# A change to a kernel

A Trainium2 kernel in raw Bass. Each change is traced through the code before it is run; then its result is given, and at the end why.

## The inputs

From the reference program:

~~~python
D_MODEL = 1024
BATCH = 1
SEQ = 256
DEPTH = 1
MOBA_HEADS = 8
MOBA_HEAD_DIM = 64
MOBA_WIDTH = MOBA_HEADS * MOBA_HEAD_DIM
MOBA_BLOCK = 256
MOBA_TOPK = 3
MOBA_QCHUNK = 16
HGRN_HEADS = 4
HGRN_EXPAND = 128
HGRN_HEAD_DIM = 128
HGRN_WIDTH = HGRN_HEADS * HGRN_EXPAND
HGRN_CHUNK = 64
IN_SIZES = (MOBA_WIDTH, MOBA_WIDTH, MOBA_WIDTH,
            HGRN_WIDTH, HGRN_WIDTH, HGRN_WIDTH, HGRN_WIDTH,
            D_MODEL, D_MODEL)
IN_COLS = sum(IN_SIZES)
PEER_HEADS = 8
PEER_NKEYS = 128
PEER_EXPERTS = PEER_NKEYS * PEER_NKEYS
PEER_KEY_DIM = 128
PEER_HALF = PEER_KEY_DIM // 2
PEER_TOPK = 16
PEER_TOKEN_CHUNK = 512
DEEPNORM_ALPHA = (2.0 * DEPTH) ** 0.25
DEEPNORM_BETA = (8.0 * DEPTH) ** -0.25
LN_EPS = 1e-5
RMS_EPS = 1e-6
kernel_name = "hybrid_moba_hgrn2_peer_deepnorm_adaln"
F32 = jnp.float32
_drawn_inputs = setup_inputs
def setup_inputs(seed: int = 0) -> dict:
    key = jax.random.key(seed)
    ks = jax.random.split(key, 20)
    D, L = D_MODEL, DEPTH
    n = jax.random.normal
    return {
        'x': n(ks[0], (BATCH, SEQ, D), F32),
        'c': n(ks[1], (BATCH, D), F32),
        'w_ada': n(ks[2], (L, D, 6 * D), F32) * (0.5 * D ** -0.5),
        'b_ada': n(ks[3], (L, 6 * D), F32) * 0.01,
        'w_in': n(ks[4], (L, D, IN_COLS), F32) * D ** -0.5,
        'w_branch_a': n(ks[5], (L, MOBA_WIDTH, D), F32) * (MOBA_WIDTH ** -0.5 * DEEPNORM_BETA),
        'w_branch_b': n(ks[6], (L, HGRN_WIDTH, D), F32) * (HGRN_WIDTH ** -0.5 * DEEPNORM_BETA),
        'w_out': n(ks[7], (L, D, D), F32) * (D ** -0.5 * DEEPNORM_BETA),
        'hgrn_lb': 1.0 + 0.1 * n(ks[8], (L + 1, HGRN_WIDTH), F32),
        'hgrn_norm_g': 1.0 + 0.01 * n(ks[9], (L, HGRN_WIDTH), F32),
        'ln1_g': 1.0 + 0.01 * n(ks[10], (L, D), F32),
        'ln1_b': 0.01 * n(ks[11], (L, D), F32),
        'peer_wq': n(ks[12], (L, D, PEER_HEADS * PEER_KEY_DIM), F32) * D ** -0.5,
        'peer_subkeys': n(ks[13], (L, PEER_HEADS, 2, PEER_NKEYS, PEER_HALF), F32) * PEER_HALF ** -0.5,
        'peer_u': n(ks[14], (L, PEER_EXPERTS, D), F32) * D ** -0.5,
        'peer_v': n(ks[15], (L, PEER_EXPERTS, D), F32) * DEEPNORM_BETA,
        'ln2_g': 1.0 + 0.01 * n(ks[16], (L, D), F32),
        'ln2_b': 0.01 * n(ks[17], (L, D), F32),
    }
def setup_inputs(seed=0):
    import zlib
    import numpy as np
    out = dict(_drawn_inputs(seed))
    spreads = {}
    factors = {'b_ada': 5.304,
     'hgrn_lb': 23.841,
     'hgrn_norm_g': 200.0,
     'ln1_g': 66.909,
     'ln1_b': 66.349,
     'ln2_g': 194.414,
     'ln2_b': 188.271,
     'w_branch_a': 2.78}
    for name, (base, spread) in spreads.items():
        noise = np.random.default_rng([zlib.crc32(name.encode()), seed]).standard_normal(out[name].shape)
        drawn = base * np.exp(spread * noise) if base else spread * noise
        out[name] = __import__('jax').numpy.asarray(drawn.astype(out[name].dtype))
    for name, factor in factors.items():
        out[name] = (out[name] * factor).astype(out[name].dtype)
    return out
~~~

## The kernel

This version passes the check below. Parts that the changes do not touch are left out, as marked.

~~~python
from contextlib import ExitStack
import concourse.bass as bass
from concourse import mybir
P = 128
F32 = mybir.dt.float32
F32R = mybir.dt.float32r
U32 = mybir.dt.uint32
I32 = mybir.dt.int32
ALU = mybir.AluOpType
ACT = mybir.ActivationFunctionType
AX = mybir.AxisListType.X
T = 256
TT = T // P
D = 1024
KC = D // P
# ... lines 16 to 20 left out
NK = 128
PH = 8
TOPK = 16
# ... lines 24 to 32 left out
NG = NK // 2
RING = 4
FIRST = 6
FW = 256 * FIRST
# ... lines 37 to 56 stand in the diff
    return sum(1 for p in OH_AT if p // 2 <= g)
# ... lines 58 to 64 stand in the diff
    return m + 1 if m < ADDED else m
def used(b, h=1):
    return 2 * (b - FIRST) + h + 1
def evac_count(b):
    mine = b in DVE_EVAC
    return sum(1 for x in range(b + 1) if (x in DVE_EVAC) == mine)
def ada_at(b):
# ... lines 72 to 78 left out
    assert first >= ADA_TILES
    return out
def layer(nc, xT_d, x_d, c_d, ada1_d, ada3_d, w_ada_d, b_cols_d, b_ada_d, w1_d, ws_d, lb_d, norm_g_d, ln1_g_d, ln1_b_d, ln1_cols_d,
          keys_d, u_d, v_d, u_rows_d, ln2_g_d, ln2_b_d, x1_d, gates_d, out_d):
    with ExitStack() as ctx:
        base = nc.sbuf_base + (-nc.sbuf_base) % 64
        def sb(name, at, shape, dt=F32):
            return nc.alloc_sbuf_tensor_at(name, [P] + list(shape), dt, offset=base + 4 * at)
        def sem(name):
            return ctx.enter_context(nc.semaphore(name))
        raw = sb("raw", 0, [RING, 1024])
        w_hi = sb("w_hi", 4096, [RING, 1024], F32R)
        w_lo = sb("w_lo", 8192, [RING, 1024], F32R)
        a_hi = sb("a_hi", 12288, [KC, T], F32R)
        a_lo = sb("a_lo", 14336, [KC, T], F32R)
        SM, AR = 16384, 17344
        small_at = [SM]
        def small(name, n, dt=F32):
            at = small_at[0]
            small_at[0] += -(-n // 8) * 8
            assert small_at[0] <= AR
            return sb(name, at, [n], dt)
        ident = small("ident", P)
        iota = small("iota", P)
        c_col = small("c_col", KC)
        c_sig = small("c_sig", KC)
        sc_col = small("sc_col", KC)
        ones_col = small("ones_col", 1)
        ones_pp = small("ones_pp", P)
        token = small("token", 1)
        lb_raw = small("lb_raw", 2 * HG)
        lb_max = small("lb_max", HG)
        lb_e = small("lb_e", 2 * HG)
        lb_col = small("lb_col", HG)
        om_lb = small("om_lb", HG)
        mod1 = small("mod1", 2 * KC)
        b_cols = small("b_cols", 2 * KC)
        mod2 = small("mod2", 2 * KC)
        mod2_sum = small("mod2_sum", 2 * KC)
        decay = small("decay", HG * NCH)
        rmax = small("rmax", 2 * TT)
        rsum = small("rsum", 2 * TT)
        rinv = small("rinv", 2 * TT)
        sumsq = small("sumsq", TT * HG)
        rms = small("rms", TT * HG)
        rms_i = small("rms_i", TT * HG)
        ln_cols = small("ln_cols", 4 * KC)
        sb_cols = small("sb_cols", KC)
        warm = small("warm", 1)
        bn = small("bn", TT * 4 * 6)
        mv = small("mv", TT * 2)
        std = small("std", TT)
        rstd = small("rstd", TT)
        shift1 = small("shift1", 1)
# ... lines 133 to 139 stand in the diff
        raw1 = [sb(f"raw1_{s}", AR + 11264 + FW * s, [FW]) for s in range(CHUNK_SLOTS)]
        hi1 = [sb(f"hi1_{s}", AR + 3072 + FW * s, [FW], F32R) for s in range(2)]
        lo1 = [sb(f"lo1_{s}", AR + (6144, 32768)[s], [FW], F32R) for s in range(2)]
        ada1 = [sb(f"ada1_{s}", AR + (0, 8192, 19456)[s], [2, D]) for s in range(CHUNK_SLOTS)]
# ... lines 144 to 168 left out
        sc_row = sb("sc_row", AR + 26624, [D])
        x_nat = sb("x_nat", AR + 12800, [TT, D])
# ... lines 171 to 177 left out
        gt1 = sb("gt1", AR + 10240, [D])
# ... lines 179 to 181 left out
        x1 = sb("x1", AR + 8192, [TT, D])
        h2f = sb("h2f", AR + 20480, [KC, T])
        qpT = sb("qpT", AR + 20480, [PH, T])
        keys = sb("keys", AR + 27648, [PH, 2 * NK])
        R0 = AR + 32768
        s_cut = sb("s_cut", R0 + 256, [2, NK])
        cand = sb("cand", R0 + 512, [TOPK, TOPK])
        c_cut = sb("c_cut", R0 + 768, [TOPK * TOPK])
        top_i = sb("top_i", R0 + 1024, [4, 2, TOPK], U32)
        pos = sb("pos", R0 + 1152, [4, TOPK], U32)
        posf = sb("posf", R0 + 1216, [8, TOPK])
        top_v = sb("top_v", R0 + 1536, [2, TOPK])
# ... lines 194 to 220 stand in the diff
        ln2_b = sb("ln2_b", E0 + 4096, [D])
        z2 = sb("z2", E0 + 5120, [TT, D])
# ... lines 223 to 233 stand in the diff
            bank = pv[0] if t == 1 and k in (2, 3) else px[2 * t + k // 4]
            return bank[:, (k % 4) * P:(k % 4 + 1) * P]
        def acc_bank(b):
            return p1[b] if b < FIRST else pw[b % 2]
        iota_p = pv[0][:, 0:P]
        top_b = pv[0][:, P:P + TOPK]
        top_f = pv[0][:, P + TOPK:P + 9 * TOPK].rearrange("p (x k) -> p x k", k=TOPK)
        pos2 = pv[0][:, P + 9 * TOPK:P + 17 * TOPK].bitcast(U32)
        raw_landed = [sem(f"raw_landed{s}") for s in range(RING)]
# ... lines 243 to 290 left out
        score_done, score_used = sem("score_done"), sem("score_used")
        best_ready, gate_exp, gate_ready = sem("best_ready"), sem("gate_exp"), sem("gate_ready")
        zero_ready, zero_landed = sem("zero_ready"), sem("zero_landed")
# ... lines 294 to 302 stand in the diff
        wsplit_hi, wsplit_lo = sem("wsplit_hi"), sem("wsplit_lo")
        end_landed, y_done = sem("end_landed"), sem("y_done")
        x1_back = sem("x1_back")
# ... lines 306 to 308 left out
        block = ctx.enter_context(nc.Block())
# ... lines 310 to 317 left out
        def _(sp):
            def load_piece(m):
                if m - RING == ADDED:
                    sp.wait_ge(hi_ready, ADDED + 1)
                elif m >= RING:
                    sp.wait_ge(lo_ready, lo_count(m - RING))
                sp.dma_start(raw[:, m % RING], piece_src(m)).then_inc(raw_landed[m % RING], 16)
# ... lines 325 to 363 left out
            for b in range(FIRST + 2, NA):
# ... lines 365 to 374 left out
                if b == WQ:
                    sp.wait_ge(keys_cleared, 1)
                    for half in range(2):
                        q = slice(half * DH, (half + 1) * DH)
                        sp.dma_start(keys[q, :, half * NK:(half + 1) * NK], keys_d[q]).then_inc(keys_landed, 16)
            def load_gates(n):
                if n >= 2:
                    sp.wait_ge(w_gated, G_ROWS * (n - 1))
# ... lines 383 to 385 left out
            for m in range(UP, VP + NK):
                if m == UP + 2 * INDEX_AFTER + 6:
                    sp.wait_ge(sp_named, 1)
                    sp.wait_ge(gate_ready, 2 * TT)
                    for k in range(QUADS):
                        q = slice(k * NS, (k + 1) * NS)
                        sp.dma_start(sp_idx[q, :], sp_place[T1:P, q]).then_inc(sp_landed, 16)
                        sp.dma_start(sp_gate[q, :], gate[1][T1:P, :, :].rearrange("p h k -> p (h k)")[:, q]).then_inc(sp_landed, 16)
                if m == VP:
                    sp.wait_ge(scattered, 16 * PH * TOPK)
                    sp.wait_ge(oh_used, OH)
# ... lines 397 to 402 left out
                if GT2_LOAD <= r < GT2_LOAD + 4 * KC and (r - GT2_LOAD) % 4 == 0:
                    k = (r - GT2_LOAD) // 4
                    if k == 0:
                        sp.wait_ge(piece_used, VP + GT2_ROW)
                    if k >= 2:
                        sp.wait_ge(gt2_summed, k - 1)
                    sp.dma_start(ada2[k % 2][:, :], w_ada_d[k * P:(k + 1) * P, 3 * D:4 * D]).then_inc(ada2_landed[k % 2], 16)
# ... lines 410 to 419 left out
        def _(pool):
            n = [0]
            def link(ins):
                n[0] += 1
                ins.then_inc(pool_chain, 1)
                pool.wait_ge(pool_chain, n[0])
            def split_lo(m):
                pool.wait_ge(hi_ready, m + 1)
                nc.gpsimd.tensor_tensor(w_lo[:, m % RING], raw[:, m % RING], w_hi[:, m % RING].bitcast(F32), ALU.subtract) \
# ... lines 429 to 432 left out
            link(nc.gpsimd.memset(ident[:, :], 0.0))
            nc.gpsimd.affine_select(out=ident[:, :], in_=ident[:, :], compare_op=ALU.not_equal, fill=1.0,
                                    base=0, pattern=[[-1, P]], channel_multiplier=1).then_inc(consts, 1)
            link(nc.gpsimd.iota(dist[:, 0:P].bitcast(I32), pattern=[[-1, P]], base=0, channel_multiplier=1))
            link(nc.gpsimd.iota(dist[:, P:3 * P].bitcast(I32), pattern=[[-1, 2 * P]], base=P, channel_multiplier=1))
            link(nc.gpsimd.tensor_copy(dist[:, :], dist[:, :].bitcast(I32)))
            link(nc.gpsimd.affine_select(out=dist[:, 0:P], in_=dist[:, 0:P], compare_op=ALU.is_ge, fill=FAR,
                                         base=0, pattern=[[-1, P]], channel_multiplier=1))
            nc.gpsimd.affine_select(out=dist[:, P:3 * P], in_=dist[:, P:3 * P], compare_op=ALU.is_ge, fill=FAR,
                                    base=P, pattern=[[-1, 2 * P]], channel_multiplier=1).then_inc(consts, 1)
            link(nc.gpsimd.iota(token[:, :].bitcast(I32), pattern=[[0, 1]], base=0, channel_multiplier=1))
            nc.gpsimd.tensor_copy(token[:, :], token[:, :].bitcast(I32))
            link(nc.gpsimd.iota(iota[:, :].bitcast(I32), pattern=[[1, P]], base=0, channel_multiplier=0))
            nc.gpsimd.tensor_copy(iota[:, :], iota[:, :].bitcast(I32)).then_inc(consts, 1)
# ... lines 447 to 450 left out
            table = gates_d.rearrange("(n i f) o -> n i (f o)", i=P, n=ZERO_DMAS)
            def clear(first, last):
                for n in range(first, last):
                    pool.wait_ge(lo_ready, 4 + 46 * n // ZERO_DMAS)
                    pool.dma_start(table[n].rearrange("i (a f) -> i a f", f=ZERO),
                                   zero[:, :].unsqueeze(1).broadcast_to([P, NK * P // ZERO // ZERO_DMAS, ZERO])) \
# ... lines 457 to 460 left out
            nc.gpsimd.affine_select(out=aT[:, :, :, :].rearrange("p a h t -> p (a h) t"),
                                    in_=aT[:, :, :, :].rearrange("p a h t -> p (a h) t"),
                                    compare_op=ALU.is_ge, fill=0.0, base=0,
# ... lines 464 to 469 left out
            pool.dma_start(w_lo[:, ADDED % RING], piece_src(ADDED), accum_op=ALU.add).then_inc(lo_added, 16)
# ... lines 471 to 478 left out
            for h in range(PH):
                if h % 4 == 0:
                    pool.wait_ge(gate_ready, h // 4 + 1)
                if h:
                    pool.wait_ge(scattered, 16 * TOPK * h)
                for k in range(TOPK):
# ... lines 485 to 506 stand in the diff
            pool.dma_start(ln1_g[:, :], ln1_g_d.partition_broadcast(P)).then_inc(x1_back, 16)
            pool.dma_start(ln1_b[:, :], ln1_b_d.partition_broadcast(P)).then_inc(x1_back, 16)
            pool.dma_start(gt2_b[:, :], b_ada_d[0:1, 5 * D:6 * D].rearrange("a n -> (a n)").partition_broadcast(P)) \
                .then_inc(gt2_bias_landed, 16)
            pool.dma_start(ln2_g[:, :], ln2_g_d.partition_broadcast(P)).then_inc(end_landed, 16)
            pool.dma_start(ln2_b[:, :], ln2_b_d.partition_broadcast(P)).then_inc(end_landed, 16)
# ... lines 513 to 520 stand in the diff
                q = slice(half * 512, (half + 1) * 512)
                pool.wait_ge(zn_ready, half + 1)
                nc.gpsimd.tensor_tensor(z2[:, 0, q], z2[:, 0, q], ln2_g[:, q], ALU.mult).then_inc(z2_scaled, 1)
                pool.wait_ge(z2_scaled, 2 * half + 1)
# ... lines 525 to 528 left out
        def _(act):
            def copy(out, in_, **kw):
                return nc.scalar.activation(out, in_, ACT.Copy, **kw)
            def split_hi(m):
                act.wait_ge(raw_landed[m % RING], 16 * (m // RING + 1))
                if m >= RING:
                    act.wait_ge(piece_used, m - RING + 1)
                if m == ADDED:
                    copy(w_lo[:, m % RING], raw[:, m % RING], scale=-1.0).then_inc(neg_ready, 1)
                copy(w_hi[:, m % RING], raw[:, m % RING]).then_inc(hi_ready, 1)
            def take_query(r):
                act.wait_ge(piece_used, used(WQ + r))
                copy(qpT[:, 2 * r:2 * r + 2], pw[r % 2][:, :].rearrange("p (c t) -> p c t", c=2)).then_inc(act_took, 1)
# ... lines 542 to 547 left out
            def split_hi1(c):
# ... lines 549 to 551 left out
                copy(hi1[c % 2][:, :], raw1[c % CHUNK_SLOTS][:, :]).then_inc(hi1_ready, 1)
            for half in range(2):
                act.wait_ge(sc_row_done, half + 1)
                copy(sc_row[:, half * 512:(half + 1) * 512], (pw[0], px[0])[half][:, :]).then_inc(sc_row_ready, 1)
            act.wait_ge(raw1_landed[0], 16)
            copy(hi1[0][:, 0:FW // 2], raw1[0][:, 0:FW // 2]).then_inc(hi1_ready, 1)
            for c in range(KC):
# ... lines 559 to 564 left out
                if c == 0:
                    act.wait_ge(raw1_head_landed, 16)
                    copy(hi1[0][:, FW // 2:FW], raw1[0][:, FW // 2:FW]).then_inc(hi1_ready, 1)
# ... lines 568 to 574 left out
            for e in range(FIRST):
# ... lines 576 to 582 left out
                else:
                    copy(vh[:, r], src[:, :]).then_inc(act_took, 1)
            for b in range(FIRST + 2, NA):
# ... lines 586 to 591 left out
                if VA <= e < VA + 2:
                    r = e - VA
                    copy(va[:, :, r * 256:(r + 1) * 256], pw[s][:, :].rearrange("p (a n) -> p a n", a=TT)).then_inc(act_took, 1)
# ... lines 595 to 603 left out
                for lo, dst in ((GA, sig_a), (GB, sig_b)):
                    if lo <= e < lo + 4:
                        r = e - lo
                        copy(dst[:, 2 * r:2 * r + 2], pw[s][:, :].rearrange("p (c t) -> p c t", c=2)).then_inc(act_took, 1)
# ... lines 608 to 629 left out
                if b == 15:
                    for t, src in enumerate((pv[1], px[3])):
                        act.wait_ge(kl_done, t + 1)
                        copy(kl_nat[:, t], src[:, :].rearrange("p (h t) -> p h t", h=HG)).then_inc(kl_ready, 1)
                if b == 19:
                    for t, src in enumerate((px[3], pv[0])):
                        act.wait_ge(o_done, t + 1)
                        copy(o_nat[:, t], src[:, :]).then_inc(o_copied, 1)
                h = b - 13
                if 0 <= h < HEADS:
                    act.wait_ge(s_max, h + 1)
                    x = h % 2
                    for t, q in enumerate((slice(0, P), slice(P, 3 * P))):
                        last = nc.scalar.activation(prob[:, x, q], prob[:, x, q], ACT.Exp,
                                                    bias=rmax[:, 2 * x + t:2 * x + t + 1],
                                                    accum_out=rsum[:, 2 * x + t:2 * x + t + 1])
                    last.then_inc(p_exp, 1)
                h = b - 14
                if 0 <= h < HEADS:
# ... lines 649 to 651 left out
                    copy(pT[:, :], px[1][:, 0:3 * P]).then_inc(pT_ready, 1)
# ... lines 653 to 655 left out
                for h in range(1, HEADS, 2):
                    if b == h + 15:
                        act.wait_ge(pv_done, h + 1)
                        copy(yaT[:, h // 2], px[2][:, 0:T]).then_inc(ya_copied, 1)
# ... lines 660 to 664 left out
                if b == 22:
                    act.wait_ge(ya_copied, HEADS // 2)
                    copy(y_hi[:, 0:4], yaT[:, :, :]).then_inc(act_hi, 1)
# ... lines 668 to 672 left out
                if BRANCH <= e < BRANCH + 4:
                    r = e - BRANCH
                    act.wait_ge(mix_ready, r + 1)
                    copy(m_hi[:, 2 * r:2 * r + 2], mix[:, :].rearrange("p (c t) -> p c t", c=2)).then_inc(m_hi_ready, 1)
# ... lines 677 to 679 left out
                if e == WOUT + 3:
# ... lines 681 to 688 left out
                    def h2_hi(t, half):
                        q = slice(half * 4, half * 4 + 4)
                        copy(a_hi[:, q, t * P:(t + 1) * P], h2f[:, q, t * P:(t + 1) * P]).then_inc(h2_hi_ready, 1)
                    root(0)
                    act.wait_ge(shift1_ready, 1)
                    for half in range(2):
                        q = slice(half * 512, (half + 1) * 512)
# ... lines 696 to 720 left out
            split_hi(UP + 2)
            take_query(3)
            split_hi(UP + 3)
            def split_w(v):
# ... lines 725 to 731 stand in the diff
                copy(W[:, row:NK, t:t + 4], px[n % 4][:, :].rearrange("p (t j) -> p j t", t=4)[:, row:NK]) \
                    .then_inc(g_upper_taken, 1)
            for g in range(NG):
# ... lines 735 to 750 stand in the diff
                src = pw[g % 2][:, 0:2 * TD].rearrange("p (j t) -> p j t", j=2)
                left = TD - 4 * taken(g)
                last = nc.scalar.activation(W[:, 2 * g:2 * g + 2, 0:left], src[:, :, 0:left], ACT.Gelu)
                if left < TD:
                    last = nc.scalar.activation(src[:, :, left:TD], src[:, :, left:TD], ACT.Gelu)
                last.then_inc(u_out, 1)
                split_hi(UP + 2 * g + 5)
                if 2 * g + 1 in OH_AT:
                    take_upper(OH_AT.index(2 * g + 1))
                for n in range(2 * TT):
                    if g == EXP_AFTER[n]:
                        h = slice(n % 2 * 4, n % 2 * 4 + 4)
                        act.wait_ge(best_ready, n + 1)
                        if n == 3:
                            copy(ident_r[:, :], ident[:, :])
                            for wide, part in ((rep_hi, a_hi), (rep_lo, a_lo)):
                                copy(wide[:, :, :, :], part[:, :, TD:T].unsqueeze(2).broadcast_to([P, KC, QUADS, NS]))
                        nc.scalar.activation(gate[n // 2][:, h], gate[n // 2][:, h], ACT.Exp).then_inc(gate_exp, 1)
# ... lines 769 to 778 stand in the diff
            nc.scalar.activation(warm[:, :], ones_col[:, :], ACT.Sqrt)
            for t in range(TT):
                act.wait_ge(var2_ready, t + 1)
                nc.scalar.activation(std[:, t:t + 1], std[:, t:t + 1], ACT.Sqrt).then_inc(std2_ready, 1)
# ... lines 783 to 787 left out
                else:
                    act.wait_ge(rstd_ready, 1)
                    copy(z2[:, 1, 0:512], px[2][:, :], scale=rstd[:, 1:2]).then_inc(zn_ready, 1)
        @block.tensor
        def _(pe):
# ... lines 793 to 798 left out
            def weights(m):
                return w_hi[:, m % RING], w_lo[:, m % RING]
            def columns_piece(m, out, act_chunk=0, chunks=KC, cols=P, halves=None, x_hi=a_hi, x_lo=a_lo):
# ... lines 802 to 811 left out
                for c in range(cols // P):
                    q = slice(c * P, (c + 1) * P)
# ... lines 814 to 817 left out
            def rows_piece(b, h, x_hi, x_lo, late=False):
                hi, lo = (w.rearrange("p (k c) -> p k c", k=KC // 2) for w in weights(2 * (b - FIRST) + h))
                for t in range(TT):
                    q = slice(t * P, (t + 1) * P)
# ... lines 822 to 828 left out
            def rows_block(b, x_hi, x_lo):
                for t, bk in enumerate((pw[b % 2], pv[b % 2])):
                    q = slice(t * P, (t + 1) * P)
# ... lines 832 to 975 left out
            for b in range(FIRST, NA):
                for h in range(2):
# ... lines 978 to 997 left out
                    elif b < WOUT:
# ... lines 999 to 1002 left out
                        columns_piece(m, (pw, pv)[h][b % 2], act_chunk=HG * h, chunks=HG, cols=2 * P,
# ... lines 1004 to 1009 left out
            def scores(n):
                t, c = divmod(n, PH // 2)
                if t == 0:
                    pe.wait_ge(act_took, evac_count(WQ + c))
                else:
                    pe.wait_ge(score_used, 2 * c + 2)
# ... lines 1016 to 1019 left out
            def u_piece(g, e):
# ... lines 1021 to 1030 left out
                three(pw[g % 2][:, e * TD:(e + 1) * TD], [(hi[:, k], lo[:, k], a_hi[:, k, 0:TD], a_lo[:, k, 0:TD])
                                                          for k in range(KC)]).then_inc(piece_used, 1)
            def transposed():
                pe.wait_ge(gate_ready, 2 * TT)
                for a, src in enumerate((ij[1][:, 0], ij[1][:, 1], gate[1][:, :, :])):
                    last = nc.tensor.transpose(pv[1][:, a * P:(a + 1) * P], src.rearrange("p h k -> p (h k)"), ident[:, :])
# ... lines 1037 to 1052 stand in the diff
                for y in range(4):
                    last = nc.tensor.matmul(px[n % 4][:, y * P:(y + 1) * P], oh_i[n % 2][:, y], oh_j[n % 2][:, y],
                                            start=True, stop=True)
                last.then_inc(oh_used, 1)
# ... lines 1057 to 1059 left out
            for g in range(NG):
                for e in range(2):
                    u_piece(g, e)
                    if 2 * g + e in OH_AT:
                        one_hots(OH_AT.index(2 * g + e))
                if g in SCORES_AFTER:
# ... lines 1066 to 1079 stand in the diff
                pe.wait_ge(lo_ready, lo_count(VP + v))
                pe.wait_ge(wsplit_lo, v + 1)
            pe.wait_ge(g_lower_taken, OH)
            pe.wait_ge(g_upper_taken, OH)
            for v in range(NK - RING):
# ... lines 1085 to 1088 left out
                if v == GT2_ADD:
                    pe.wait_ge(gt2_summed, KC)
                    for half in range(2):
                        last = nc.tensor.matmul(pw[half][:, :], ones_pp[:, :], gt2_acc[:, half * 512:(half + 1) * 512],
                                                start=True, stop=True)
                    last.then_inc(gt2_done, 1)
# ... lines 1095 to 1101 stand in the diff
            v_part(NK - RING, 0, (1,))
            v_ready(NK - 1)
            v_part(NK - 1, 0, (0,)).then_inc(y_done, 1)
            for v in range(NK - RING + 1, NK):
                last = v_part(v, 0, (1,))
            last.then_inc(y_done, 1)
            for half in range(2):
                for v in range(NK - RING, NK):
# ... lines 1110 to 1112 left out
        def _(dve):
            v = nc.vector
            chain = {"n": 0, "at": None}
            def link(ins):
                chain["n"] += 1
                ins.then_inc(dve_chain, 1)
                dve.wait_ge(dve_chain, chain["n"] if chain["at"] is None else chain["at"] + chain["n"])
# ... lines 1120 to 1122 left out
            def split_lo(m):
                dve.wait_ge(hi_ready, m + 1)
                v.tensor_tensor(w_lo[:, m % RING], raw[:, m % RING], w_hi[:, m % RING].bitcast(F32), ALU.subtract).then_inc(lo_ready, 1)
# ... lines 1126 to 1138 left out
            def split_lo1(c):
# ... lines 1140 to 1142 left out
                v.tensor_tensor(lo1[c % 2][:, :], raw1[c % CHUNK_SLOTS][:, :], hi1[c % 2][:, :].bitcast(F32), ALU.subtract) \
                    .then_inc(lo1_ready, 1)
            def split_lo1_half(h):
                q = slice(h * FW // 2, (h + 1) * FW // 2)
                dve.wait_ge(hi1_ready, h + 1)
                v.tensor_tensor(lo1[0][:, q], raw1[0][:, q], hi1[0][:, q].bitcast(F32), ALU.subtract).then_inc(lo1_ready, 1)
# ... lines 1149 to 1158 left out
            def h_lo(c):
                dve.wait_ge(h_hi_ready, c + 1)
                v.tensor_tensor(a_lo[:, c], xT[:, c], a_hi[:, c].bitcast(F32), ALU.subtract).then_inc(h_lo_ready, 1)
# ... lines 1162 to 1186 left out
            for b in range(FIRST, NA):
# ... lines 1188 to 1229 left out
                if b == 8:
# ... lines 1231 to 1235 left out
                    v.tensor_tensor(q_e[:, :].rearrange("p (n c) -> p n c", c=CH), bc,
                                    bc[:, :, CH // 2:CH // 2 + 1].broadcast_to(full), ALU.subtract).then_inc(d_ready, 1)
                    v.tensor_tensor(k_l[:, :].rearrange("p (n c) -> p n c", c=CH),
                                    bc[:, :, CH - 1:CH].broadcast_to(full), bc, ALU.subtract).then_inc(d_ready, 1)
# ... lines 1240 to 1288 left out
                if b == 22:
                    dve.wait_ge(act_hi, 2)
                    v.tensor_tensor(y_lo[:, 0:4], yaT[:, :, :], y_hi[:, 0:4].bitcast(F32), ALU.subtract).then_inc(act_lo, 1)
# ... lines 1292 to 1336 left out
                if e == WQ - 1:
# ... lines 1338 to 1352 left out
                    def h2_lo(t, half):
                        k = slice(half * 4, half * 4 + 4)
                        dve.wait_ge(h2_hi_ready, 2 * half + t + 1)
                        v.tensor_tensor(a_lo[:, k, t * P:(t + 1) * P], h2f[:, k, t * P:(t + 1) * P],
                                        a_hi[:, k, t * P:(t + 1) * P].bitcast(F32), ALU.subtract).then_inc(h2_lo_ready, 1)
# ... lines 1358 to 1402 left out
            def lower_half(i):
# ... lines 1404 to 1406 left out
                v.match_replace(s_cut[:, 1], top_v[:, 1, 0:8], s[1], NEG).then_inc(score_used, 1)
# ... lines 1408 to 1411 left out
            def candidates(i):
                dve.wait_ge(score_used, i + 1)
# ... lines 1414 to 1441 left out
            full = [P, 8, TOPK, TOPK]
            def matches():
                need(at["places"])
                at["hit"] = go(v.tensor_tensor(eq[:, :, :, :], posf[:, :, :].unsqueeze(3).broadcast_to(full),
                                               iota16.unsqueeze(1).unsqueeze(1).broadcast_to(full), ALU.is_equal))
            def keyed():
                need(at["named"])
                need(at["hit"])
                at["key"] = go(v.tensor_tensor(eq[:, :, :, :], eq[:, :, :, :], top_f.unsqueeze(2).broadcast_to(full), ALU.mult))
            def names(t, n):
                need(at["key"])
                at["last"] = go(v.tensor_reduce(ij[t][:, :, 4 * n:4 * n + 4].rearrange("p a h k -> p h a k"),
                                                eq[:, :, :, :].rearrange("p (h a) k c -> p h a k c", a=2), AX, ALU.add))
            at = {}
            steps = (upper_half, lower_half, candidates, best_eight, next_eight)
            def gates(t, n):
                h = slice(4 * n, 4 * n + 4)
                need(at["last"])
                v.tensor_tensor(gate[t][:, h], best[t][:, h], best[t][:, h, 0:1].broadcast_to([P, 4, TOPK]), ALU.subtract) \
                    .then_inc(best_ready, 1)
                if t == 0:
                    need(go(v.tensor_scalar(place_f[:, h], ij[0][:, 1, h], float(P), token[:, 0:1], ALU.mult, ALU.add)))
                    v.scalar_tensor_tensor(place[:, h], ij[0][:, 0, h], float(P * P), place_f[:, h], ALU.mult, ALU.add)
                elif n == 1:
                    v.scalar_tensor_tensor(sp_place[:, :].rearrange("p (h k) -> p h k", h=PH), ij[1][:, 1], float(P), ij[1][:, 0],
                                           ALU.mult, ALU.add).then_inc(sp_named, 1)
            def normal(t, n):
                h, q = slice(4 * n, 4 * n + 4), slice(t * PH + 4 * n, t * PH + 4 * n + 4)
                dve.wait_ge(gate_exp, 2 * t + n + 1)
                need(go(v.tensor_reduce(gsum[:, q], gate[t][:, h], AX, ALU.add)))
                need(go(v.reciprocal(ginv[:, q], gsum[:, q])))
                v.tensor_tensor(gate[t][:, h], gate[t][:, h], ginv[:, q].unsqueeze(2).broadcast_to([P, 4, TOPK]),
                                ALU.mult).then_inc(gate_ready, 1)
            def one_hots(n):
                k, t = n % 2, T1 - 4 * n - 4
                if n == 0:
                    dve.wait_ge(idx_ready, 1)
                if n >= 2:
                    dve.wait_ge(oh_used, n - 1)
# ... lines 1481 to 1486 left out
            def take_lower(n):
                rows, t = OH_AT[n] // 2 * 2, TD - 4 * n - 4
                dve.wait_ge(g_upper_taken, n + 1)
                dve.wait_ge(u_out, OH_AT[n] // 2)
                w = W[:, 0:rows, t:t + 4]
                v.tensor_tensor(w, px[n % 4][:, :].rearrange("p (t j) -> p j t", t=4)[:, 0:rows], w, ALU.mult) \
                    .then_inc(g_lower_taken, 1)
            def gate_u(g):
                dve.wait_ge(u_out, g + 1)
                dve.wait_ge(g_upper_taken, taken(g))
                w = W[:, 2 * g:2 * g + 2, TD - 4 * taken(g):TD]
# ... lines 1498 to 1504 stand in the diff
                if i == 3:
                    places()
                    matches()
# ... lines 1508 to 1514 left out
            for i in range(PH - 1, TT * PH):
# ... lines 1516 to 1519 left out
                if i == PH:
                    normal(0, 1)
                if i % 4 == 3:
                    t, n = i // PH, i // 4 % 2
# ... lines 1524 to 1532 left out
            def gate_w(r):
                dve.wait_ge(g_landed[r // G_ROWS % 2], 16 * (r // G_ROWS // 2 + 1))
                dve.wait_ge(u_out, r // 2 + 1)
                v.tensor_tensor(W[:, r, 0:P], W[:, r, 0:P], g_row[:, r % (2 * G_ROWS)], ALU.mult).then_inc(w_gated, 1)
            def split_w(r):
# ... lines 1538 to 1544 stand in the diff
                        split_w(r)
                split_lo(UP + p + 3)
                if p == NORMAL_AT:
                    normal(1, 0)
                    normal(1, 1)
                if p == OH_AT[0] - 3:
                    one_hots(0)
                    one_hots(1)
                if p in OH_AT:
                    n = OH_AT.index(p)
                    take_lower(n)
# ... lines 1556 to 1561 stand in the diff
                    gate_u(p // 2)
            split_lo(VP + 3)
            gate_w(RING)
            for r in range(RING, NK):
                if r + 1 < NK:
# ... lines 1567 to 1581 stand in the diff
                        ins = v.scalar_tensor_tensor(sp_acc[:, :], row[:, :], sp_w[:, c:c + 1], sp_acc[:, :], ALU.mult, ALU.add)
                    ins.then_inc(sp_added, 1)
                if GT2_SUM <= r < GT2_SUM + 4 * KC and (r - GT2_SUM) % 4 == 0:
                    k = (r - GT2_SUM) // 4
# ... lines 1586 to 1593 left out
                if r == GT2_ADD + 4:
                    dve.wait_ge(gt2_done, 1)
                    dve.wait_ge(gt2_bias_landed, 16)
                    for half in range(2):
                        q = slice(half * 512, (half + 1) * 512)
# ... lines 1599 to 1612 stand in the diff
                dve.wait_ge(y_done, 2 * t + half + 1)
                link(v.tensor_tensor(y[:, :], y[:, :], gt2_b[:, q], ALU.mult))
                link(v.scalar_tensor_tensor(y[:, :], x1_b[:, t, q], ALPHA, y[:, :], ALU.mult, ALU.add))
# ... lines 1616 to 1629 left out
            v.scalar_tensor_tensor(px[2][:, :], px[2][:, :], mv[:, 2:3], ln2_g[:, 0:512], ALU.subtract, ALU.mult)
# ... lines 1631 to 1633 left out
            link(v.scalar_tensor_tensor(px[3][:, :], px[3][:, :], mv[:, 2:3], ln2_g[:, 512:1024], ALU.subtract, ALU.mult))
            v.scalar_tensor_tensor(z2[:, 1, 512:1024], px[3][:, :], rstd[:, 1:2], ln2_b[:, 512:1024], ALU.mult, ALU.add) \
                .then_inc(z2_ready, 1)
def kernel(**inputs):
# ... lines 1638 to 1649 left out
    qa, ka, va, hq, hf, hi, hg, ga, gb = np.split(w_in, cuts, axis=1)
    br = [a[k][0].reshape(HG, P, 4, 256).transpose(2, 1, 0, 3).reshape(4, P, 1, 1024) for k in ("w_branch_a", "w_branch_b")]
    w1 = np.concatenate([hf, hq, hi], axis=1).reshape(KC, P, FW)
    ada1, ada3 = (a["w_ada"][0][:, q:q + 2 * D].reshape(D, 2, KC, P).transpose(2, 3, 1, 0) for q in (0, 3 * D))
    ws = np.concatenate([columns(qa), columns(ka), rows(va), rows(hg),
                         columns(ga), columns(gb), np.concatenate(br, axis=2).reshape(4, P, 2048),
                         rows(a["w_out"][0]), columns(a["peer_wq"][0])])
    u = a["peer_u"][0].reshape(P, NG, 2, KC, P).transpose(1, 4, 2, 3, 0).reshape(NG, P, 2048)
    v = a["peer_v"][0].reshape(P, NK, D).transpose(1, 0, 2)
    u_rows = a["peer_u"][0].reshape(P, NK, D).transpose(1, 0, 2).reshape(NK * P, D)
    arrays = {
        "xT": a["x"][0].T, "x": a["x"][0], "c": a["c"][0].reshape(KC, P).T, "ada1": ada1, "ada3": ada3, "w_ada": a["w_ada"][0][:, 2 * D:],
        "b_cols": a["b_ada"][0, 0:2 * D].reshape(2, KC, P).transpose(2, 1, 0).reshape(P, 2 * KC), "b_ada": a["b_ada"],
        "w1": w1, "ws": ws, "lb": a["hgrn_lb"].reshape(2, HG, P).transpose(2, 0, 1).reshape(P, 2 * HG),
        "norm_g": a["hgrn_norm_g"][0], "ln1_g": a["ln1_g"][0], "ln1_b": a["ln1_b"][0],
        "ln1_cols": np.concatenate([y.reshape(KC, P).T for y in (a["ln1_b"][0], a["ln1_g"][0], a["b_ada"][0, 3 * D:4 * D],
                                                                 a["b_ada"][0, 4 * D:5 * D])], axis=1),
        "keys": a["peer_subkeys"][0].transpose(1, 3, 0, 2).reshape(P, PH, NK),
# ... lines 1668 to 1678 left out
~~~

## The check

Each version is built for the chip and then run in the instruction-level simulator with its race detector on. The run must end, and the outputs must be finite and agree with the reference within bounds. A version can fail by a data race, a semaphore race, a deadlock, NaN or inf, wrong values, a read of memory that it has not written, or a refusal by the build. The simulator fills memory that was never written with NaN and refuses most reads of bytes that still belong to an earlier tile.

## Change 1, to the kernel above

~~~diff
--- before.py
+++ after.py
@@ -37,20 +37,21 @@
 UP = 2 * (NA - FIRST)
 VP = UP + NK
 SCORES_AFTER = (4, 8, 11, 14)
-NS = 32
+NS = 16
 TD = T - NS
 T1 = TD - P
 QUADS = P // NS
 POOL_PIECES = 22
-EXP_AFTER = (8, 16, 28, 38)
-NORMAL_AT = 79
-INDEX_AFTER = 40
+EXP_AFTER = (8, 16, 28, 37)
+NORMAL_AT = 77
+INDEX_AFTER = 39
 OH = T1 // 4
-OH_AT = [86 + 13 * n // 8 for n in range(OH)]
+OH_AT = [85 + 10 * n // 7 for n in range(OH)]
 GA_U = OH_AT[0] // 2
-SUM_AT = [4 + 7 * c // 4 for c in range(NS)]
-GELU_AT = SUM_AT[-1] + 2
-ADD_AT = [GELU_AT + 4 + 7 * c // 4 for c in range(NS)]
+DOT_AT = [4 + 5 * c // 2 for c in range(NS)]
+GELU_AT = DOT_AT[-1] + 1
+ADD_AT = [GELU_AT + 8 + 3 * c for c in range(NS)]
+X1_AT = 106
 ZERO = 256
 ZERO_DMAS = 16
 def taken(g):
@@ -58,7 +59,7 @@
 ADA_W, ADA_SLOTS = 1024, 4
 ADA_TILES = 3 * KC
 CHUNK_SLOTS = 3
-GT2_ROW, GT2_LOAD, GT2_SUM, GT2_ADD = 66, 70, 72, 112
+GT2_ROW, GT2_LOAD, GT2_SUM, GT2_ADD = 62, 70, 72, 112
 G_ROWS = 4
 ADDED = 2 * (WQ - FIRST) + 1
 def lo_count(m):
@@ -133,7 +134,7 @@
         shift = small("shift", 1)
         gsum = small("gsum", TT * PH)
         ginv = small("ginv", TT * PH)
-        sel = small("sel", NS)
+        sel = small("sel", 32)
         sp_idx = small("sp_idx", NS, I32)
         sp_gate = small("sp_gate", NS)
         sp_w = small("sp_w", NS)
@@ -194,27 +195,25 @@
         best = [sb("best0", R0 + 1712, [PH, TOPK]), sb("best1", R0 + 2816, [PH, TOPK])]
         ij = [sb("ij0", R0 + 1840, [2, PH, TOPK]), sb("ij1", R0 + 2560, [2, PH, TOPK])]
         X0 = AR + NK * TD
-        eq = sb("eq", X0 + 1024, [8, TOPK, TOPK])
-        gate = [sb("gate0", X0 + 3328, [PH, TOPK]), sb("gate1", R0 + 2432, [PH, TOPK])]
-        place = sb("place", X0 + 3456, [PH, TOPK], I32)
-        sp_place = sb("sp_place", X0 + 3584, [P], I32)
-        ident_r = sb("ident_r", X0 + 3840, [P], F32R)
-        h2_rep = sb("h2_rep", X0, [D])
-        rep_hi = sb("rep_hi", X0 + 1024, [KC, QUADS, NS], F32R)
-        rep_lo = sb("rep_lo", X0 + 2048, [KC, QUADS, NS], F32R)
-        sp_acc = sb("sp_acc", X0, [D])
-        sp_row = [sb(f"sp_row{k}", X0 + 1024 * (k + 1), [D]) for k in range(3)]
+        eq = sb("eq", X0, [8, TOPK, TOPK])
+        rep_hi = sb("rep_hi", X0, [KC, QUADS, NS], F32R)
+        rep_lo = sb("rep_lo", X0 + 1024, [KC, QUADS, NS], F32R)
+        sp_row = [sb(f"sp_row{k}", X0 + 1024 * k, [D]) for k in range(2)]
+        ident_r = sb("ident_r", R0 + 2944, [P], F32R)
+        sp_place = sb("sp_place", AR + (NK - 3) * TD, [P], I32)
+        gate = [sb("gate0", AR + (NK - 2) * TD, [PH, TOPK]), sb("gate1", R0 + 2432, [PH, TOPK])]
+        place = sb("place", AR + (NK - 1) * TD, [PH, TOPK], I32)
         place_f = sb("place_f", R0 + 2096, [PH, TOPK])
         zero = sb("zero", AR + 35328, [ZERO])
         W = sb("W", AR, [NK, TD])
         oh_i = [sb(f"oh_i{k}", AR + 32768 + 1024 * k, [4, P]) for k in range(2)]
         oh_j = [sb(f"oh_j{k}", AR + 32768 + 1024 * k + 512, [4, P]) for k in range(2)]
-        ws_hi = sb("ws_hi", AR + 32768, [RING, TD], F32R)
-        ws_lo = sb("ws_lo", AR + 33664, [RING, TD], F32R)
+        ws_hi = sb("ws_hi", AR + 32768, [RING, T], F32R)
+        ws_lo = sb("ws_lo", AR + 33792, [RING, T], F32R)
         idx = sb("idx", AR + 34816, [3, P])
-        g_row = sb("g_row", AR + 34560, [2 * G_ROWS, P])
-        assert base + 4 * (R0 + 2944) <= nc.sbuf_usable_end
-        E0, E_ROWS = AR, 42
+        g_row = sb("g_row", AR + 34816, [2 * G_ROWS, P])
+        assert base + 4 * (R0 + 3072) <= nc.sbuf_usable_end
+        E0, E_ROWS = AR, 40
         x1_b = sb("x1_b", E0, [TT, D])
         gt2_b = sb("gt2_b", E0 + 2048, [D])
         ln2_g = sb("ln2_g", E0 + 3072, [D])
@@ -223,11 +222,13 @@
         ln1_g = sb("ln1_g", E0 + 7168, [D])
         ln1_b = sb("ln1_b", E0 + 8192, [D])
         ada2 = [sb(f"ada2_{s}", AR + 12288 + 1024 * s, [D]) for s in range(2)]
+        sp_acc = sb("sp_acc", AR + 9216, [D])
         gt2_acc = sb("gt2_acc", AR + 10240, [D])
         def bank(name):
             return ctx.enter_context(nc.psum_tensor(name, [P, 512], F32))
         pw = [bank("pw0"), bank("pw1")]
-        pv = [bank("pv0"), bank("pv1")]
+        pv_two = ctx.enter_context(nc.psum_tensor("pv", [P, 1024], F32))
+        pv = [pv_two[:, 0:512], pv_two[:, 512:1024]]
         px = [bank("px0"), bank("px1"), bank("px2"), bank("px3")]
         p1 = [pw[1], pv[0], pv[1], px[1], px[2], px[3]]
         def x1_columns(t, k):
@@ -294,9 +295,9 @@
         idxT_done, idx_ready = sem("idxT_done"), sem("idx_ready")
         scattered = sem("scattered")
         g_landed = [sem(f"g_landed{s}") for s in range(2)]
-        sp_named, sp_landed, sp_prod, sp_summed, sp_added = (sem(s) for s in (
-            "sp_named", "sp_landed", "sp_prod", "sp_summed", "sp_added"))
-        sp_row_landed = [sem(f"sp_row_landed{k}") for k in range(3)]
+        sp_named, sp_landed, sp_summed, sp_added = (sem(s) for s in (
+            "sp_named", "sp_landed", "sp_summed", "sp_added"))
+        sp_row_landed = [sem(f"sp_row_landed{k}") for k in range(2)]
         u_out, u_gated, w_gated = sem("u_out"), sem("u_gated"), sem("w_gated")
         oh_ready, oh_used, g_lower_taken, g_upper_taken = (sem(s) for s in (
             "oh_ready", "oh_used", "g_lower_taken", "g_upper_taken"))
@@ -485,22 +486,15 @@
                     nc.gpsimd.indirect_dma_start(gates_d, bass.IndirectOffsetOnAxis(ap=place[:, h, k:k + 1], axis=0),
                                                  gate[0][:, h, k:k + 1], None, compute_op=ALU.add).then_inc(scattered, 16)
             def fetch(table, x):
-                nc.gpsimd.indirect_dma_start(sp_row[x % 3][:, :], None, table, bass.IndirectOffsetOnAxis(
-                    ap=sp_idx[:, x % NS:x % NS + 1], axis=0)).then_inc(sp_row_landed[x % 3], 16)
-            def fetched(x):
-                pool.wait_ge(sp_row_landed[x % 3], 16 * (x // 3 + 1))
+                nc.gpsimd.indirect_dma_start(sp_row[x % 2][:, :], None, table, bass.IndirectOffsetOnAxis(
+                    ap=sp_idx[:, x % NS:x % NS + 1], axis=0)).then_inc(sp_row_landed[x % 2], 16)
             pool.wait_ge(scattered, 16 * TOPK * PH)
             pool.wait_ge(sp_landed, 32 * QUADS)
-            pool.wait_ge(idx_ready, 3)
-            for c in range(NS + 2):
-                if c < NS:
-                    if c >= 3:
-                        pool.wait_ge(sp_summed, c - 2)
-                    fetch(u_rows_d, c)
+            pool.wait_ge(idxT_done, 2)
+            for c in range(NS):
                 if c >= 2:
-                    fetched(c - 2)
-                    nc.gpsimd.tensor_tensor(sp_row[(c - 2) % 3][:, :], sp_row[(c - 2) % 3][:, :], h2_rep[:, :], ALU.mult) \
-                        .then_inc(sp_prod, 1)
+                    pool.wait_ge(sp_summed, c - 1)
+                fetch(u_rows_d, c)
             pool.wait_ge(piece_used, VP + E_ROWS)
             pool.wait_ge(x1_spilled, 16)
             pool.dma_start(x1_b[:, :, :], x1_d.rearrange("(a p) n -> p a n", p=P)).then_inc(x1_back, 16)
@@ -513,8 +507,8 @@
             pool.wait_ge(sp_summed, NS)
             v_rows = v_d.rearrange("j i d -> (j i) d")
             for c in range(NS):
-                if c >= 3:
-                    pool.wait_ge(sp_added, c - 1)
+                if c >= 2:
+                    pool.wait_ge(sp_added, c)
                 fetch(v_rows, NS + c)
             pool.wait_ge(end_landed, 32)
             for half in range(2):
@@ -725,7 +719,7 @@
                 act.wait_ge(w_gated, v + 1)
                 if v >= RING:
                     act.wait_ge(piece_used, VP + v - RING + 1)
-                copy(ws_hi[:, v % RING], W[:, v]).then_inc(wsplit_hi, 1)
+                copy(ws_hi[:, v % RING, 0:TD], W[:, v]).then_inc(wsplit_hi, 1)
             def take_upper(n):
                 act.wait_ge(oh_used, n + 1)
                 row, t = OH_AT[n] // 2 * 2, TD - 4 * n - 4
@@ -735,16 +729,15 @@
                 if g == 8:
                     act.wait_ge(x1_spilled, 16)
                 if g == NG - 1:
+                    act.wait_ge(scattered, 16 * PH * TOPK)
                     for r in range(RING):
                         split_w(r)
                 split_hi(UP + 2 * g + 4)
+                if g == NG - 2:
+                    act.wait_ge(sp_landed, 32 * QUADS)
                 if g == INDEX_AFTER + 1:
                     act.wait_ge(idxT_done, 1)
                     copy(idx[:, :, :], pv[1][:, 0:3 * P].rearrange("p (a t) -> p a t", a=3)).then_inc(idx_ready, 1)
-                if g == INDEX_AFTER + 2:
-                    act.wait_ge(idxT_done, 2)
-                    for half in range(2):
-                        copy(h2_rep[:, half * 512:(half + 1) * 512], px[2 + half][:, :]).then_inc(idx_ready, 1)
                 if 2 * g in OH_AT:
                     take_upper(OH_AT.index(2 * g))
                 act.wait_ge(piece_used, UP + 2 * g + 2)
@@ -769,10 +762,6 @@
             for v in range(NK - RING):
                 split_hi(VP + v + RING)
                 split_w(v + RING)
-                if v in SUM_AT:
-                    c = SUM_AT.index(v)
-                    act.wait_ge(sp_prod, c + 1)
-                    copy(sp_row[c % 3][:, :], sp_row[c % 3][:, :], accum_out=sp_w[:, c:c + 1]).then_inc(sp_summed, 1)
                 if v == GELU_AT:
                     act.wait_ge(sp_summed, NS)
                     nc.scalar.activation(sp_w[:, :], sp_w[:, :], ACT.Gelu).then_inc(sp_summed, 1)
@@ -1037,16 +1026,14 @@
                 last.then_inc(idxT_done, 1)
             def repeated():
                 pe.wait_ge(gate_exp, 2 * TT)
-                pe.wait_ge(score_used, TT * PH)
+                pe.wait_ge(idx_ready, 1)
                 for k in range(KC):
-                    out = px[2 + k // 4][:, (k % 4) * P:(k % 4 + 1) * P]
+                    out = pv[k // 4][:, (k % 4) * P:(k % 4 + 1) * P]
                     for x, part in enumerate((rep_hi, rep_lo)):
                         last = nc.tensor.matmul(out, part[:, k].rearrange("p q t -> p (q t)"), ident_r[:, :], start=x == 0, stop=x == 1)
                 last.then_inc(idxT_done, 1)
             def one_hots(n):
                 pe.wait_ge(oh_ready, n + 1)
-                if n == 2:
-                    pe.wait_ge(idx_ready, 3)
                 if n >= 4:
                     pe.wait_ge(g_lower_taken, n - 3)
                     pe.wait_ge(g_upper_taken, n - 3)
@@ -1066,14 +1053,15 @@
                     scores(4 + SCORES_AFTER.index(g))
                 if g == INDEX_AFTER:
                     transposed()
+                if g == INDEX_AFTER + 2:
                     repeated()
             def v_part(v, t, halves=(0, 1)):
                 m = VP + v
                 hi, lo = weights(m)
-                q = slice(P * t, (P, TD)[t])
+                q = slice(P * t, P * t + P)
                 for x, (l, r) in enumerate(((ws_hi, hi), (ws_hi, lo), (ws_lo, hi))):
                     for half in halves:
-                        last = nc.tensor.matmul(px[2 * t + half][0:(P, T1)[t], :], l[:, v % RING, q], r[:, half * 512:(half + 1) * 512],
+                        last = nc.tensor.matmul(px[2 * t + half][:, :], l[:, v % RING, q], r[:, half * 512:(half + 1) * 512],
                                                 start=v == 0 and x == 0, stop=v == NK - 1 and x == 2)
                 return last
             def v_ready(v):
@@ -1095,7 +1083,8 @@
             pe.wait_ge(sp_named, 1)
             pe.wait_ge(sp_added, NS + 1)
             for half in range(2):
-                nc.tensor.matmul(px[2 + half][T1:P, :], sel[:, :], sp_acc[:, half * 512:(half + 1) * 512], start=True, stop=True)
+                nc.tensor.matmul(px[2 + half][P - 32:P, :], sel[:, :], sp_acc[:, half * 512:(half + 1) * 512],
+                                 start=False, stop=False)
             for v in range(NK - RING, NK - 1):
                 v_ready(v)
                 v_part(v, 0, (0,))
@@ -1498,7 +1487,8 @@
                 v.tensor_tensor(w, pw[g % 2][:, 0:2 * TD].rearrange("p (j t) -> p j t", j=2)[:, :, TD - 4 * taken(g):TD], w, ALU.mult) \
                     .then_inc(u_gated, 1)
             dve.wait_ge(zero_landed, 16 * ZERO_DMAS)
-            v.tensor_reduce(sel[:, :], ident[:, :].rearrange("p (q t) -> p t q", q=QUADS), AX, ALU.add)
+            v.memset(sel[:, 0:32 - NS], 0.0)
+            v.tensor_reduce(sel[:, 32 - NS:32], ident[:, :].rearrange("p (q t) -> p t q", q=QUADS), AX, ALU.add)
             for i in range(PH - 1):
                 for step in steps:
                     step(i)
@@ -1538,7 +1528,7 @@
                 dve.wait_ge(wsplit_hi, r + 1)
                 if r >= RING:
                     dve.wait_ge(piece_used, VP + r - RING + 1)
-                v.tensor_tensor(ws_lo[:, r % RING], W[:, r], ws_hi[:, r % RING].bitcast(F32), ALU.subtract).then_inc(wsplit_lo, 1)
+                v.tensor_tensor(ws_lo[:, r % RING, 0:TD], W[:, r], ws_hi[:, r % RING, 0:TD].bitcast(F32), ALU.subtract).then_inc(wsplit_lo, 1)
             for p in range(m - UP - 3, 2 * NG):
                 if p == 2 * NG - 1:
                     for r in range(RING):
@@ -1556,6 +1546,9 @@
                     if n + 2 < OH:
                         one_hots(n + 2)
                 if p == 2 * NG - 3:
+                    dve.wait_ge(oh_used, OH)
+                    v.memset(ws_hi[:, :, TD:T].bitcast(F32), 0.0)
+                    v.memset(ws_lo[:, :, TD:T].bitcast(F32), 0.0)
                     for r in range(RING):
                         gate_w(r)
                 if p % 2 and p // 2 >= GA_U:
@@ -1567,15 +1560,22 @@
                     gate_w(r + 1)
                 split_lo(VP + r)
                 split_w(r)
+                if r in DOT_AT:
+                    c = DOT_AT.index(r)
+                    row = sp_row[c % 2]
+                    dve.wait_ge(idxT_done, 2)
+                    dve.wait_ge(sp_row_landed[c % 2], 16 * (c // 2 + 1))
+                    v.tensor_tensor_reduce(row[:, :], row[:, :], pv_two[:, :], 1.0, 0.0, ALU.mult, ALU.add, sp_w[:, c:c + 1]) \
+                        .then_inc(sp_summed, 1)
                 if r in ADD_AT:
                     c = ADD_AT.index(r)
-                    x = NS + c
-                    row = sp_row[x % 3]
+                    row = sp_row[c % 2]
                     if c == 0:
+                        dve.wait_ge(sp_landed, 32 * QUADS)
                         dve.wait_ge(sp_summed, NS + 1)
                         v.tensor_tensor(sp_w[:, :], sp_w[:, :], sp_gate[:, :], ALU.mult).then_inc(sp_added, 1)
                     dve.wait_ge(sp_added, c + 1)
-                    dve.wait_ge(sp_row_landed[x % 3], 16 * (x // 3 + 1))
+                    dve.wait_ge(sp_row_landed[c % 2], 16 * ((NS + c) // 2 + 1))
                     if c == 0:
                         ins = v.tensor_scalar(sp_acc[:, :], row[:, :], sp_w[:, 0:1], None, ALU.mult)
                     else:
@@ -1599,14 +1599,13 @@
                         ins = v.tensor_tensor(gt2_b[:, q], pw[half][:, :], gt2_b[:, q], ALU.add)
                     ins.then_inc(gt2_added, 1)
                     dve.wait_ge(gt2_added, 1)
-                if r == 88:
+                if X1_AT <= r < X1_AT + 4:
+                    t = (r - X1_AT) % TT
                     dve.wait_ge(x1_back, 48)
-                    for t in range(TT):
-                        last = v.tensor_tensor(x1_b[:, t], x1_b[:, t], ln1_g[:, :], ALU.mult)
-                    link(last)
-                    for t in range(TT):
-                        last = v.tensor_tensor(x1_b[:, t], x1_b[:, t], ln1_b[:, :], ALU.add)
-                    link(last)
+                    if r < X1_AT + TT:
+                        link(v.tensor_tensor(x1_b[:, t], x1_b[:, t], ln1_g[:, :], ALU.mult))
+                    else:
+                        link(v.tensor_tensor(x1_b[:, t], x1_b[:, t], ln1_b[:, :], ALU.add))
             dve.wait_ge(end_landed, 32)
             def residual(t, half):
                 y, q = px[2 * t + half], slice(half * 512, (half + 1) * 512)
~~~

### Trace

1. Hunks in order.
   - Constants: NS=16, so TD=240, T1=112, QUADS=8, OH=28. The schedules become OH_AT=85+10n//7, DOT_AT, GELU_AT=42, ADD_AT, X1_AT=106, INDEX_AFTER=39, NORMAL_AT=77, and GT2_ROW=62.
   - `sel` becomes 32 wide.
   - `eq`, `rep_hi`, `rep_lo`, `sp_row` (now two), `ident_r`, `sp_place`, `gate0`, `place`, `ws_hi`, `ws_lo`, `g_row` and `sp_acc` move; E_ROWS is 40.
   - `pv` becomes halves of one two-bank tensor.
   - `sp_prod` and `h2_rep` go, with their Pool products and ACT sums.
   - ACT gains waits on `scattered` and `sp_landed`. PE writes `repeated` to pv and the `sel` matmul accumulates. DVE gains dot products, memsets and split x1 steps.

2. Addresses in words from AR. W is 128*240=30720, so X0=30720. `eq` is 2048 long and ends at 32768, which is R0. `rep_hi` and `rep_lo` fill the same 2048, as do the two `sp_row`. `ws_hi` is 32768..33792, `ws_lo` 33792..34816, `g_row` 34816..35840, `ident_r` 35712..35840. The end in bytes is 4*(17344+35840)=212736 plus base. The Trainium skill's SBUF page gives about 208 KiB usable, 212992 bytes, so 256 bytes remain for base. The printed lines do not give `nc.sbuf_base`; nothing shows an overflow.

3. Do `sp_place`, `gate0` and `place` survive inside W rows 125, 126, 127? Each is 128 words, columns 0..127 of a 240-word row. `take_upper` writes rows up to 127 at `t = TD - 4n - 4`, whose minimum is 240-112=128, so it misses them. Gelu writes columns 0:left, with left=128 at the end. Rows 124/125 are written at g=62, after `act.wait_ge(sp_landed, 32 * QUADS)`=256=16 DMAs*16. Rows 126/127 come at g=63, after `scattered` reaches 16*128. Both close.

4. Does `repeated` overwrite live pv data? It runs after g=41 and waits `gate_exp` 4 and `idx_ready` 1. The latter is ACT's copy out of pv[1] at g=40, after `transposed` at g=39. `gate_exp` 4 follows `best_ready` 4, which follows all DVE uses of `top_f` and `pos2`, and all score reads, so dropping the `score_used` wait loses nothing. `iota_p = pv[0][:, 0:P]` is also there. The body of DVE `one_hots` is left out; if it compares with `iota_p` rather than SBUF `iota`, the values would be destroyed. That deciding line is not printed, so this stays a risk, not a finding.

5. `repeated` values: part[:, k] has 128 columns (q,t), times `ident_r`; row q*16+t gets token 240+t, features k*128 onward. Each k does start, then accumulates, before the next k clears the bank's bits, so the pairs add correctly. `ident_r` and the reps precede the fourth `gate_exp` increment on ACT.

6. Row fetches. Pool waits `idxT_done` 2, so PE has finished with the reps before `sp_row` overwrites them. Fetch c waits `sp_summed` c-1, i.e. dot c-2, the slot's last user. Dot c waits 16*(c//2+1): c=0 16, c=7 64, c=15 128. V phase: Pool waits `sp_summed` 16, and slot counts continue at (16+c)//2+1, so c=0 gives 144. Fetch c≥2 waits `sp_added` c; the scaling gives 1 and add j gives j+2, so add c-2 gives c. Add 15 reaches 17=NS+1 for PE. No increment can satisfy an earlier wait.

7. Is `tensor_tensor_reduce` legal? It has one SBUF input and one PSUM input of 1024 fp32 over two banks, with the output in SBUF. The Trainium skill's PSUM page allows VectorE one PSUM tensor input, and its advanced page allows reading several banks. After `repeated` no printed line writes pv while dots run to r=41. GELU_AT=42 on ACT waits `sp_summed` 16; DVE at r=41 needs only ACT splits already issued, so no cycle.

8. `sp_acc` at 9216..10240 overlaps W rows 38..42. Its first write is DVE r=50, after DVE's own `split_w(42)`, which waited for ACT's copy; DVE's own read there is covered because `split_w(50)` waits `piece_used` VP+47, and PE had waited `wsplit_lo` 47 for that piece. x1 and the LN loads end at 9216 and wait for VP+40, which is row 40*240=9600. `ada2` at 12288..14336 ends in row 59; GT2_ROW 62 covers it. `gt2_acc` ends at row 46, and its work starts at r=72.

9. V matmul with padding. `v_part` for t=1 reads columns 128..255; 240..255 come from the memsets at p=125. Those wait `oh_used` 28, so the one-hot tiles beneath are dead. PE waits `wsplit_lo`, which later DVE instructions raise, and the splits write only 0:TD, so slots keep zeros. px[2], px[3] rows 112..127 are written as zeros. The memset goes through an F32 view of an F32R tile; zero is exact, and no printed rule refuses it.

10. `sel`: columns 0..15 are zero, 16..31 sum `ident` over q, giving 1 at p%16==t. The output is partitions 96..127, a legal column tile, M=32. `start=False` adds onto quadrant bits set by v=0, and the sum reaches rows 112..127 only. The last v pieces add on with stop. It closes.

11. One-hot schedule. PE at p=85,86,87 needs `oh_ready` 1,2,3; DVE makes 0 and 1 at p=82 and number 2 at p=85, after `take_lower(0)`. That needs `g_upper_taken` 1, from ACT g=42 after piece 85, and PE has passed it. At p=123 PE needs `oh_ready` 28, made at DVE p=120 after `oh_used` 26. SP at VP waits `oh_used` 28, reached without piece VP. At p=77 `normal` waits `gate_exp` 4 from ACT g=37, which needs pieces through UP+79 only; the left-out lines before the p loop decide the rest.

12. `g_row` now also covers `ident_r` and `best1`. SP's `oh_used` 28 follows `repeated` on PE and all gate work. The order against the `sp_gate` read of `gate1` rests on left-out SP lines; the old `g_row` overlapped `gate1` too, though at row 5 instead of row 3, a spot not decidable from the printed lines.

13. x1 steps at r=106..109 multiply both halves, then add, each linked, with `x1_back` 48 awaited; ordered.

14. Weighing: no printed line shows a failure. The riskiest new access is `repeated` into pv, closed by `gate_exp` 4 and `idx_ready` 1 as far as shown. Residual doubt lies in the unseen `one_hots` body, the 256-byte margin and builder rules for the memset. The forecast is a pass.

Verdict before the run: it passes the check (chance of passing: 62 in 100).

### Result

The version passed the check. It also gave the right result on a Trainium2 chip.

## Why change 1 passed

A near version failed with a data race:

~~~text
RaceCondition: Single-core race (core 0)
READ(ident_r_161) without proper synchronization with prior op WRITE(oh_i1_170) which is DVE instruction #702, but this READ is only synchronized with DVE instructions through #692.
Prior Instruction I-11958 : DVE TensorScalarPtr out=[dt.float32@oh_i1_170_set+256:[[512, 128], [1, 128]]] in=[dt.float32@iota_55_set:[[128, 128], [1, 128]], dt.float32@idx_175_set+106:[[384, 128], [1, 1]], dt.float32@idx_175_set+362:[[384, 128], [1, 1]]] op0=AluOpType.is_equal reverse0=False op1=AluOpType.mult reverse1=False apply_transpose=False is_tensor_scalar_addr=False is_scalar_tensor_tensor=False is_tensor_tensor_scan=False negate_second_output=False 
[cut]
~~~

From that version to this one:

~~~diff
--- before.py
+++ after.py
@@ -43,9 +43,9 @@
 QUADS = P // NS
 POOL_PIECES = 22
-EXP_AFTER = (8, 16, 28, 38)
-NORMAL_AT = 79
-INDEX_AFTER = 40
+EXP_AFTER = (8, 16, 28, 37)
+NORMAL_AT = 77
+INDEX_AFTER = 39
 OH = T1 // 4
-OH_AT = [86 + 13 * n // 8 for n in range(OH)]
+OH_AT = [85 + 10 * n // 7 for n in range(OH)]
 GA_U = OH_AT[0] // 2
 DOT_AT = [4 + 5 * c // 2 for c in range(NS)]
@@ -200,8 +200,8 @@
         rep_lo = sb("rep_lo", X0 + 1024, [KC, QUADS, NS], F32R)
         sp_row = [sb(f"sp_row{k}", X0 + 1024 * k, [D]) for k in range(2)]
-        ident_r = sb("ident_r", R0 + 1344, [P], F32R)
-        sp_place = sb("sp_place", R0 + 2224, [P], I32)
-        gate = [sb("gate0", X0 - 256, [PH, TOPK]), sb("gate1", R0 + 2432, [PH, TOPK])]
-        place = sb("place", X0 - 128, [PH, TOPK], I32)
+        ident_r = sb("ident_r", R0 + 2944, [P], F32R)
+        sp_place = sb("sp_place", AR + (NK - 3) * TD, [P], I32)
+        gate = [sb("gate0", AR + (NK - 2) * TD, [PH, TOPK]), sb("gate1", R0 + 2432, [PH, TOPK])]
+        place = sb("place", AR + (NK - 1) * TD, [PH, TOPK], I32)
         place_f = sb("place_f", R0 + 2096, [PH, TOPK])
         zero = sb("zero", AR + 35328, [ZERO])
@@ -734,4 +734,6 @@
                         split_w(r)
                 split_hi(UP + 2 * g + 4)
+                if g == NG - 2:
+                    act.wait_ge(sp_landed, 32 * QUADS)
                 if g == INDEX_AFTER + 1:
                     act.wait_ge(idxT_done, 1)
~~~

The weakest place is `ident_r`, which PE reads in `repeated()` while DVE is already building one-hot tiles. The near version put it at `R0 + 1344`, so it covered words 1344 to 1472 from R0. `oh_i1` starts at 1024, and the message's write at `+256` covers 1280 to 1408: 64 words are shared.

Nothing orders that pair. DVE `one_hots` waits `idx_ready` 1 for n=0 and `oh_used` only for `n >= 2`. `idx_ready` follows the transposes, not `repeated()`, which signals through the second `idxT_done`. The message agrees: the read of `ident_r` was synchronized only through DVE #692, and the write is #702.

The line that cures this race is `ident_r = sb("ident_r", R0 + 2944, [P], F32R)`. The one-hot tiles end at R0+2048, so the bytes are disjoint. The unordered timing remains, since the repair adds no wait between this pair: its only new wait is ACT's on `sp_landed`, and the constants put none there. That the old address with the new schedule would still race is not run.

The new bytes are later covered by `g_row` (R0+2048 to 3072). At VP SP executes `sp.wait_ge(oh_used, OH)`, and every `oh_used` past `repeated()` follows it in PE order. The gate loads themselves are partly left out, so that closing is likely. The address arithmetic comes from the code; the pair comes from the message.

The trace in hindsight. No step that the verdict rests on proves false. Step 1 errs in listing `ws_hi` among the tiles that move: it stays at `AR + 32768` and only widens from TD to T columns. The forecast rested on many closed checks, but none compared `ident_r` with `oh_i1`, the pair the near version broke. Step 2 gave its address, 35712 to 35840, and step 12 treated its later overlap with `g_row`. Step 14 instead called `repeated` into pv the riskiest access. Step 3 soundly closed `sp_place`, `gate0` and `place`, which the near diff also moved.

Step 4's doubt over `one_hots` is settled for the printed operation: the near version's message shows `iota_55_set`, an SBUF tensor, as its input. The pass settles step 2's 256-byte margin and step 9's F32 view for the build. Steps 11 and 12 leaned on left-out lines; the simulator run found no race there.

To carry over. When a tile moves beneath buffers that another engine fills early, compare its word range with every tile sharing that region, and ask whether those writers wait for the tile's last reader, not merely for an earlier step on the reader's engine.
